# A change to a kernel

A Trainium2 kernel in Tile for eight cores. Each change is traced through the code before it is run; then its result is given, and at the end why.

## The inputs

From the reference program:

~~~python
D_MODEL = 1024
BATCH = 1
SEQ = 256
DEPTH = 2
CHUNK = 64
D_MIX = D_MODEL
CONV_GROUPS = 8
CONV_GROUP_DIM = 64
W_CONV = CONV_GROUPS * CONV_GROUP_DIM
CONV_K = 3
LRU_HEADS = 8
LRU_HEAD_DIM = 64
W_LRU = LRU_HEADS * LRU_HEAD_DIM
LRU_CONV_K = 4
RG_C = 8.0
D_IN_TOT = 3 * W_CONV + 2 * W_LRU
D_FF = 3584
N_EXPERTS = 8
TOP_K = 2
N_DENSE = (DEPTH + 1) // 2
N_MOE = DEPTH // 2
EPS = 1e-6
kernel_name = "hybrid_shortconv_rglru_moe_trunk"
_drawn_inputs = setup_float32
def setup_float32(seed: int = 0) -> dict:
    key = jax.random.key(0)
    ks = jax.random.split(key, 24)
    f32 = jnp.float32
    nrm = lambda k, shape, fan_in: jax.random.normal(k, shape, f32) * (fan_in ** -0.5)
    u = jax.random.uniform(ks[11], (DEPTH, W_LRU), f32, minval=0.9, maxval=0.999)
    a0 = u ** (1.0 / RG_C)
    lam = jnp.log(a0) - jnp.log1p(-a0)
    return {
        "x": jax.random.normal(ks[0], (BATCH, SEQ, D_MODEL), f32),
        "norm_mix": 1.0 + 0.02 * jax.random.normal(ks[1], (DEPTH, D_MODEL), f32),
        "norm_ffn": 1.0 + 0.02 * jax.random.normal(ks[2], (DEPTH, D_MODEL), f32),
        "norm_final": 1.0 + 0.02 * jax.random.normal(ks[3], (D_MODEL,), f32),
        "w_in": nrm(ks[4], (DEPTH, D_MODEL, D_IN_TOT), D_MODEL),
        "conv_w": nrm(ks[5], (DEPTH, CONV_K, W_CONV), CONV_K),
        "lru_conv_w": nrm(ks[6], (DEPTH, LRU_CONV_K, W_LRU), LRU_CONV_K),
        "lru_conv_b": 0.02 * jax.random.normal(ks[7], (DEPTH, W_LRU), f32),
        "lru_wa": nrm(ks[8], (DEPTH, LRU_HEADS, LRU_HEAD_DIM, LRU_HEAD_DIM), LRU_HEAD_DIM),
        "lru_ba": 0.02 * jax.random.normal(ks[9], (DEPTH, W_LRU), f32),
        "lru_wx": nrm(ks[10], (DEPTH, LRU_HEADS, LRU_HEAD_DIM, LRU_HEAD_DIM), LRU_HEAD_DIM),
        "lru_bx": 0.02 * jax.random.normal(ks[12], (DEPTH, W_LRU), f32),
        "lru_lambda": lam,
        "w_out": nrm(ks[13], (DEPTH, D_MIX, D_MODEL), D_MIX),
        "ffn_w_gate": nrm(ks[14], (N_DENSE, D_MODEL, D_FF), D_MODEL),
        "ffn_w_up": nrm(ks[15], (N_DENSE, D_MODEL, D_FF), D_MODEL),
        "ffn_w_down": nrm(ks[16], (N_DENSE, D_FF, D_MODEL), D_FF),
        "w_router": nrm(ks[17], (N_MOE, D_MODEL, N_EXPERTS), D_MODEL),
        "moe_w_gate": nrm(ks[18], (N_MOE, N_EXPERTS, D_MODEL, D_FF), D_MODEL),
        "moe_w_up": nrm(ks[19], (N_MOE, N_EXPERTS, D_MODEL, D_FF), D_MODEL),
        "moe_w_down": nrm(ks[20], (N_MOE, N_EXPERTS, D_FF, D_MODEL), D_FF),
    }
def setup_float32(seed=0):
    import zlib
    import numpy as np
    out = dict(_drawn_inputs(seed))
    spreads = {}
    factors = {'norm_final': 8.996, 'lru_ba': 26.99, 'lru_bx': 8.0}
    for name, (base, spread) in spreads.items():
        noise = np.random.default_rng([zlib.crc32(name.encode()), seed]).standard_normal(out[name].shape)
        drawn = base * np.exp(spread * noise) if base else spread * noise
        out[name] = __import__('jax').numpy.asarray(drawn.astype(out[name].dtype))
    for name, factor in factors.items():
        out[name] = (out[name] * factor).astype(out[name].dtype)
    return out
def setup_inputs():
    return {k: jnp.asarray(v).astype(jnp.bfloat16) for k, v in setup_float32(0).items()}
~~~

## The kernel

This version passes the check below.

~~~python
from contextlib import ExitStack
from concourse import mybir
import concourse.bass as bass
from concourse.masks import make_identity, make_upper_triangular
BF = mybir.dt.bfloat16
FH = mybir.dt.float16
F32 = mybir.dt.float32
U32 = mybir.dt.uint32
I32 = mybir.dt.int32
ALU = mybir.AluOpType
AF = mybir.ActivationFunctionType
AX = mybir.AxisListType
EPS = 1e-6
ET = mybir.EngineType
GROUPS = [list(range(8))]
A = ("core_a", "core_b", "hbm")
def input_shard_spec():
    return {
        "conv_w": (None, None, A),
        "lru_conv_w": (None, None, A),
        "lru_conv_b": (None, A),
        "lru_wa": (None, A, None, None),
        "lru_ba": (None, A),
        "lru_wx": (None, A, None, None),
        "lru_bx": (None, A),
        "lru_lambda": (None, A),
        "ffn_w_gate": (None, None, A),
        "ffn_w_up": (None, None, A),
        "ffn_w_down": (None, A, None),
        "moe_w_gate": (None, A, None, None),
        "moe_w_up": (None, A, None, None),
        "moe_w_down": (None, A, None, None),
    }
def kernel(tc, ins, outs):
    nc = tc.nc
    V, S, G, T = nc.vector, nc.scalar, nc.gpsimd, nc.tensor
    pid = nc.partition_id()
    out = outs[0]
    x = ins["x"]
    with (
        tc.sbuf_pool(name="cst", bufs=1) as cst,
        tc.sbuf_pool(name="wts", bufs=1) as wts,
        tc.sbuf_pool(name="act", bufs=1) as act,
        tc.sbuf_pool(name="rot", bufs=2) as rot,
        tc.psum_pool(name="ps", bufs=4) as ps,
        tc.psum_pool(name="pa", bufs=1) as pa,
        tc.manual_schedule(engines={ET.PE, ET.Activation, ET.DVE, ET.Pool}),
    ):
        S.preload_act_table_set("natural_log_exp_and_others")
        xs = wts.tile([128, 2, 1024], BF, name="xs", tag="md0")
        xsrc = x[0].rearrange("(b p) d -> p b d", p=128)
        for b in range(2):
            nc.sync.dma_start(out=xs[:, b, :], in_=xsrc[:, b, :])
        vr = cst.tile([40, 128], BF, name="vr")
        S.dma_start(out=vr[0:16, :], in_=ins["norm_mix"].rearrange("l (c p) -> (l c) p", p=128))
        wri = cst.tile([128, 2, 2, 64], BF, name="wri")
        sv = cst.tile([32, 128], BF, name="sv")
        V.memset(sv[:], 0.0)
        onb = cst.tile([128, 128], BF, name="onb")
        V.memset(onb[:], 1.0)
        C0, C1 = slice(0, 64), slice(64, 128)
        S.dma_start(out=sv[0:6, C0], in_=ins["conv_w"].rearrange("l j c -> (l j) c"))
        S.dma_start(out=sv[0:8, C1], in_=ins["lru_conv_w"].rearrange("l j c -> (l j) c"))
        idf = cst.tile([128, 128], F32, name="idf")
        make_identity(nc, idf[:])
        idh = cst.tile([128, 128], FH, name="idh")
        V.tensor_copy(idh[:], idf[:])
        idb = cst.tile([128, 128], BF, name="idb")
        V.tensor_copy(idb[:], idf[:])
        G.dma_start(out=sv[8:10, C1], in_=ins["lru_conv_b"][:, :])
        G.dma_start(out=sv[10:12, C0], in_=ins["lru_bx"][:, :])
        G.dma_start(out=sv[10:12, C1], in_=ins["lru_ba"][:, :])
        G.dma_start(out=sv[12:14, C1], in_=ins["lru_lambda"][:, :])
        onk = cst.tile([128, 1], BF, name="onk")
        V.memset(onk[:], 1.0 / 1024)
        oneh = cst.tile([1, 128], FH, name="oneh")
        V.memset(oneh[:], 1.0)
        eps = cst.tile([128, 1], F32, name="eps")
        V.memset(eps[:], EPS)
        io8 = cst.tile([128, 8], F32, name="io8")
        for e in range(8):
            G.memset(io8[:, e:e + 1], float(e))
        tri = cst.tile([128, 128], BF, name="tri")
        make_upper_triangular(nc, tri[:])
        def warm(n):
            pw = ps.tile([128, 128], F32, name="pw", tag="mm")
            for _ in range(n):
                T.matmul(pw[:], lhsT=onb[:], rhs=onb[:], start=True, stop=True)
        onw = cst.tile([128, 256], BF, name="onw")
        G.memset(onw[:], 1.0)
        warm(36)
        own = act.tile([40, 1024], BF, name="own", tag="t2")
        wrt = cst.tile([128, 8, 8], BF, name="wrt")
        mark = cst.tile([1, 16], F32, name="mark")
        gate = []
        def load(out, in_):
            one = nc.sync.dma_start(out=out, in_=in_)
            for g in gate[-1:]:
                tc.add_manual_dep(one.ins, g.ins.name,
                                  mybir.DependencyInfo(mybir.DependencyClass.Sync, mybir.DependencyReason.DATA),
                                  reason="bulk loads follow the exchange")
        win, wo = [], []
        for l in range(2):
            mixw = wts.tile([128, 3584], BF, name="mix%d" % l, tag="mix%d" % l)
            win.append(mixw[:, 0:2560].rearrange("p (k g c) -> p k g c", k=8, g=5))
            wo.append(mixw[:, 2560:3584])
        fgu = wts.tile([128, 8, 896], BF, name="fgu", tag="fgu")
        fd = wts.tile([128, 4, 1024], BF, name="fd", tag="fd")
        def load_mixer(l, put):
            src = ins["w_in"][l].rearrange("(k p) (g c) -> p k g c", p=128, g=5)
            for slot, g in enumerate((0, 4, 2, 3, 1)):
                put(win[l][:, :, slot, :], src[:, :, g, bass.ds(pid * 64, 64)])
                if l == 0 and slot == 2:
                    load(wri[64:128, :, 0, :], ins["lru_wx"].rearrange("l h i j -> (h i) l j"))
                    load(wri[64:128, :, 1, :], ins["lru_wa"].rearrange("l h i j -> (h i) l j"))
            put(wo[l][0:64, :], ins["w_out"][l, bass.ds(pid * 64, 64), :])
            put(wo[l][64:128, :], ins["w_out"][l, bass.ds(pid * 64 + 512, 64), :])
        usrc0 = ins["ffn_w_up"][0].rearrange("(k p) f -> p k f", p=128)
        load(fgu[:, :, 448:512], usrc0[:, :, 384:448])
        load(fd[64:128, 3, :], ins["ffn_w_down"][0, 384:448, :])
        load_mixer(0, load)
        G.dma_start(out=vr[16:32, :], in_=ins["norm_ffn"].rearrange("l (c p) -> (l c) p", p=128))
        G.dma_start(out=vr[32:40, :], in_=ins["norm_final"].rearrange("(c p) -> c p", p=128))
        G.dma_start(out=own[0:32, :], in_=x[0, bass.ds(pid * 32, 32), :])
        G.dma_start(out=own[32:40, :], in_=ins["w_router"][0].rearrange("(c p) e -> c (p e)", p=128))
        load(fgu[:, :, 0:448], ins["ffn_w_gate"][0].rearrange("(k p) f -> p k f", p=128))
        load(fgu[:, :, 512:896], usrc0[:, :, 0:384])
        load(fd[:, 0:3, :], ins["ffn_w_down"][0, 0:384, :].rearrange("(f p) d -> p f d", p=128))
        mg, mu, md = [], [], []
        gsrc = ins["moe_w_gate"][0, 0].rearrange("(k p) f -> p k f", p=128)
        usrc = ins["moe_w_up"][0, 0].rearrange("(k p) f -> p k f", p=128)
        dsrc = ins["moe_w_down"][0, 0].rearrange("(f p) d -> p f d", p=128)
        queue = []
        def put_gu(i):
            for lst, nm, src in ((mg, "mg", gsrc), (mu, "mu", usrc)):
                t = wts.tile([128, 8, 512], BF, name="%s%d" % (nm, i), tag="%s%d" % (nm, i))
                lst.append(t)
                for part in range(4):
                    ks = slice(part * 2, part * 2 + 2)
                    load_q(t[:, ks, :], src[:, ks, i * 512:(i + 1) * 512])
        PIECES = ((0, 4), (4, 2), (6, 2))
        def cell(p, f):
            return (2 * f, 56 + f, 84 + f)[p]
        def at(p, f):
            i, g = divmod(cell(p, f), 16)
            return md[i][:, g * 256:g * 256 + PIECES[p][1] * 128]
        def put_md(i, tg):
            t = wts.tile([128, 4096], BF, name="md%d" % i, tag=tg)
            md.append(t)
            cuts = (0, 8, 16) if i < 6 else (0, 8, 12, 14, 16)
            for a, b in zip(cuts, cuts[1:]):
                g = 16 * i + a
                p = 0 if g < 56 else 1 if g < 84 else 2
                w = 2 if p == 0 else 1
                f, n = (g - cell(p, 0)) // w, (b - a) // w
                if p == 1 and f + n > 28:
                    parts = ((1, f, 28 - f, a), (2, 0, f + n - 28, a + 28 - f))
                else:
                    parts = ((p, f, n, a),)
                for p, f, n, a in parts:
                    c0, nc = PIECES[p]
                    load_q(t[:, a * 256:(a + n * w) * 256].rearrange("p (f c) -> p f c", f=n),
                           dsrc[:, f:f + n, c0 * 128:(c0 + nc) * 128])
        def load_q(o, s):
            queue.append((o, s))
        def release(n):
            for _ in range(min(n, len(queue))):
                load(*queue.pop(0))
        load_mixer(1, load_q)
        for i in range(7):
            put_gu(i)
        put_md(0, "md0")
        put_md(1, "md1")
        release(5)
        pv = ps.tile([128, 16], BF, name="pv", tag="mm")
        T.transpose(pv[:], vr[0:16, :], idb[0:16, 0:16])
        gv = cst.tile([128, 40], F32, name="gv")
        V.tensor_copy(gv[:, 0:16], pv[:])
        ss = act.tile([128, 3], F32, name="ss")
        junk = act.tile([128, 2, 1024], BF, name="junk", tag="rcv")
        xn0 = act.tile([128, 2, 1024], FH, name="xn0", tag="snd")
        xT = act.tile([128, 8, 256], FH, name="xT", tag="hT")
        cv = cst.tile([128, 32], F32, name="cv")
        warm(12)
        pv2 = ps.tile([128, 32], BF, name="pv2", tag="mm")
        pts = [pa.tile([128, 2, 256], FH, name="pt%d" % q, tag="acc%d" % q) for q in range(4)]
        S.activation(junk[:, 0, :], xs[:, 0, :], AF.Square, accum_out=ss[:, 0:1])
        S.activation(ss[:, 0:1], ss[:, 0:1], AF.Ln, scale=1.0 / 1024, bias=eps[:])
        S.activation(ss[:, 0:1], ss[:, 0:1], AF.Exp, scale=-0.5)
        S.activation(junk[:, 1, 0:512], xs[:, 1, 0:512], AF.Square, accum_out=ss[:, 1:2])
        V.tensor_scalar(xn0[:, 0, :], xs[:, 0, :], ss[:, 0:1], None, op0=ALU.mult)
        V.scalar_tensor_tensor(junk[:, 1, 512:], xs[:, 1, 512:], 1.0, xs[:, 1, 512:], op0=ALU.mult, op1=ALU.mult,
                               accum_out=ss[:, 2:3])
        V.tensor_tensor(ss[:, 1:2], ss[:, 1:2], ss[:, 2:3], op=ALU.add)
        S.activation(ss[:, 1:2], ss[:, 1:2], AF.Ln, scale=1.0 / 1024, bias=eps[:])
        S.activation(ss[:, 1:2], ss[:, 1:2], AF.Exp, scale=-0.5)
        for c in range(8):
            T.transpose(pts[c // 2][:, c % 2, 0:128], xn0[:, 0, c * 128:(c + 1) * 128], idh[:])
        warm(18)
        V.tensor_scalar(xn0[:, 1, :], xs[:, 1, :], ss[:, 1:2], None, op0=ALU.mult)
        for c in range(8):
            T.transpose(pts[c // 2][:, c % 2, 128:256], xn0[:, 1, c * 128:(c + 1) * 128], idh[:])
        T.transpose(pv2[:], sv[:], idb[0:32, 0:32])
        for c in range(8):
            if c % 2 == 0:
                V.tensor_scalar(xT[:, c, :], pts[c // 2][:, c % 2, :], gv[:, c:c + 1], None, op0=ALU.mult)
            else:
                S.activation(xT[:, c, :], pts[c // 2][:, c % 2, :], AF.Copy, scale=gv[:, c:c + 1])
            if c == 2:
                V.tensor_copy(cv[:], pv2[:])
        tap = cst.tile([128, 2, 4], F32, name="tap")
        G.memset(tap[:], 0.0)
        lp = cst.tile([128, 6, 2], F32, name="lp")
        tapd = cst.tile([128, 2, 4, 128], BF, name="tapd")
        wf = cst.tile([128, 2, 4, 128], FH, name="wf")
        cbb = cst.tile([128, 2], BF, name="cbb")
        prb = cst.tile([128, 2], F32, name="prb")
        H, L = slice(64, 128), slice(0, 64)
        H, L = slice(64, 128), slice(0, 64)
        def taps(l):
            for j in range(3):
                G.tensor_copy(tap[L, l, j:j + 1], cv[L, l * 3 + 2 - j:l * 3 + 3 - j])
            for j in range(4):
                G.tensor_copy(tap[H, l, j:j + 1], cv[H, l * 4 + 3 - j:l * 4 + 4 - j])
            G.tensor_copy(cbb[H, l:l + 1], cv[H, 8 + l:9 + l])
        def gate_consts(l):
            pb = ps.tile([128, 1], F32, name="pbias%d" % l, tag="mm")
            T.matmul(pb[:], lhsT=wri[H, l, :, :].rearrange("p a b -> p (a b)"), rhs=cbb[H, l:l + 1], start=True, stop=True)
            E = V if l == 0 else G
            for j in range(4):
                E.tensor_scalar(wf[H, l, j, :], wri[H, l, :, :].rearrange("p a b -> p (a b)"),
                                tap[H, l, j:j + 1], None, op0=ALU.mult)
            for j in range(4):
                G.tensor_scalar(tapd[:, l, j, :], idb[:], tap[:, l, j:j + 1], None, op0=ALU.mult)
            V.tensor_tensor(prb[:, l:l + 1], pb[:], cv[:, 10 + l:11 + l], op=ALU.add)
        def decay_consts():
            lam = cv[H, 12:14]
            V.scalar_tensor_tensor(lp[H, 4, :], lam, -1.0, lam, op0=ALU.mult, op1=ALU.max)
            S.activation(lp[H, 4, :], lp[H, 4, :], AF.Exp, scale=-1.0)
            S.activation(lp[H, 4, :], lp[H, 4, :], AF.Ln, bias=1.0)
            V.tensor_scalar(lp[H, 5, :], lam, -1.0, 0.0, op0=ALU.mult, op1=ALU.max)
            V.tensor_tensor(lp[H, 5, :], lp[H, 5, :], lp[H, 4, :], op=ALU.add)
            V.tensor_scalar(lp[H, 2, :], lp[H, 5, :], -8.0, None, op0=ALU.mult)
            V.tensor_scalar(lp[H, 3, :], lp[H, 5, :], -16.0, None, op0=ALU.mult)
        taps(0)
        decay_consts()
        gb = cst.tile([128, 4, 8, 32], BF, name="gb")
        pidf = cst.tile([128, 1], F32, name="pidf")
        io1 = cst.tile([128, 256], BF, name="io1")
        xr = rot.tile([128, 256], F32, name="xr0", tag="xn")
        sqx = act.tile([128, 256], BF, name="sqx", tag="sq")
        own_scale = []
        first = []
        def late_consts():
            first.append(open_step("m0", "f0"))
            pv3 = ps.tile([128, 40], BF, name="pv3", tag="mm")
            T.transpose(pv3[:], vr[:], idb[0:40, 0:40])
            V.tensor_copy(gv[:, 16:40], pv3[:, 16:40])
            po = ps.tile([128, 8, 32], BF, name="po", tag="mm")
            for c in range(8):
                T.transpose(po[:, c, :], own[0:32, c * 128:(c + 1) * 128], idb[0:32, 0:32])
            V.tensor_copy(xr[:], po[:].rearrange("p c t -> p (c t)"))
            pw8 = ps.tile([128, 8, 8], BF, name="pw8", tag="mm")
            wr8 = own[32:40, :].rearrange("c (p e) -> c e p", e=8)
            for e in range(8):
                T.transpose(pw8[:, e, :], wr8[:, e, :], idb[32:40, 32:40])
            V.tensor_copy(wrt[:].rearrange("p c e -> p e c"), pw8[:])
            G.tensor_tensor(sqx[:], xr[:], xr[:], op=ALU.mult)
            warm(44)
            pso = ps.tile([128, 32], F32, name="pso", tag="mm")
            for c in range(8):
                T.matmul(pso[:], lhsT=onb[:], rhs=sqx[:, c * 32:(c + 1) * 32], start=(c == 0), stop=(c == 7))
            own_scale.append(logscale(pso, "own"))
            for w, col in ((0, 16), (1, 8), (2, 24), (3, 32)):
                G.tensor_copy(gb[:, w], gv[:, col:col + 8].unsqueeze(2).to_broadcast([128, 8, 32]))
        def mixer(l, rhs, early=None, after_gates=None, rT=None):
            w = win[l]
            s16 = act.tile([128, 3 + 256], FH, name="s%d" % l, tag="sb")
            V.memset(s16[:, 0:3], 0.0)
            def inp(nm, g0, n, tag):
                pp = pa.tile([64 * n, 256], F32, name="p%s%d" % (nm, l), tag=tag)
                def run(ks):
                    for k in ks:
                        T.matmul(pp[:], lhsT=w[:, k, g0:g0 + n, :].rearrange("p g c -> p (g c)"), rhs=rhs(k),
                                 start=(k == 0), stop=(k == 7))
                return pp, run
            def new(nm, dt=F32):
                return act.tile([128, 256], dt, name="%s%d" % (nm, l), tag=nm)
            lo, hi = range(4), range(4, 8)
            pcg, run_cg = inp("cg", 0, 2, "acc0")
            pvu, run_vu = inp("vu", 2, 2, "acc1")
            run_cg(lo)
            run_vu(lo)
            run_cg(hi)
            gc, gl, sq, cg = new("gc"), new("gl"), new("z"), new("hs")
            bb = gc
            if rT is None:
                S.copy(cg[:], pcg[:])
            else:
                rsb = spread(rT, "m")
                V.tensor_tensor(cg[:], pcg[:], rsb[:], op=ALU.mult)
            V.tensor_scalar(gc[H, :], cg[H, :], -9.0, None, op0=ALU.max)
            S.activation(sq[H, :], gc[H, :], AF.Square, scale=0.044715 ** 0.5)
            if rT is not None:
                V.tensor_tensor(cg[L, :], cg[L, :], rsb[L, :], op=ALU.mult)
            V.scalar_tensor_tensor(gl[H, :], sq[H, :], 1.0, gc[H, :], op0=ALU.add, op1=ALU.mult)
            if early is not None:
                early()
            run_vu(hi)
            if rT is None:
                S.copy(s16[H, 3:], pvu[H, :])
                V.tensor_tensor(s16[L, 3:], pvu[L, :], cg[L, :], op=ALU.mult)
            else:
                V.tensor_tensor(s16[H, 3:], pvu[H, :], rsb[H, :], op=ALU.mult)
                V.tensor_tensor(s16[L, 3:], pvu[L, :], cg[L, :], op=ALU.mult)
            S.activation(gl[H, :], gl[H, :], AF.Exp, scale=-2.0 * 0.7978845608028654)
            S.activation(gl[H, :], gl[H, :], AF.Ln, bias=1.0)
            S.activation(gl[H, :], gl[H, :], AF.Exp, scale=-1.0)
            pb, run_b = inp("b", 4, 1, "acc2")
            run_b(range(8))
            ppre = ps.tile([128, 256], F32, name="ppre%d" % l, tag="mm")
            for j in range(4):
                T.matmul(ppre[:], lhsT=wf[H, l, j, :], rhs=s16[H, 3 - j:259 - j], start=(j == 0), stop=(j == 3))
            pz = pa.tile([128, 256], F32, name="pz%d" % l, tag="acc3")
            for j in range(4):
                T.matmul(pz[:], lhsT=tapd[:, l, j, :], rhs=s16[:, 3 - j:259 - j], start=(j == 0), stop=(j == 3))
            y = new("y", FH)
            tt, aa, a2, iu, hs = new("tt"), new("aa"), new("a2"), new("iu"), new("tt")
            V.tensor_scalar(tt[:], ppre[:], prb[:, l:l + 1], -40.0, op0=ALU.add, op1=ALU.max)
            S.activation(tt[:], tt[:], AF.Exp, scale=-1.0)
            S.activation(tt[:], tt[:], AF.Ln, bias=1.0)
            V.tensor_tensor(gl[H, :], cg[H, :], gl[H, :], op=ALU.mult)
            S.activation(tt[H, :], tt[H, :], AF.Exp, scale=-1.0)
            S.activation(a2[H, :], tt[H, :], AF.Exp, scale=lp[H, 3, l:l + 1])
            S.activation(iu[H, :], tt[L, :], AF.Exp, scale=-1.0)
            if rT is None:
                S.copy(bb[L, :], pb[:])
            else:
                V.tensor_tensor(bb[L, :], pb[:], rsb[L, :], op=ALU.mult)
            V.tensor_scalar(a2[H, :], a2[H, :], -1.0, -1e-18, op0=ALU.add, op1=ALU.min)
            S.activation(a2[H, :], a2[H, :], AF.Ln, scale=-1.0)
            S.activation(a2[H, :], a2[H, :], AF.Exp, scale=0.5)
            S.activation(aa[H, :], tt[H, :], AF.Exp, scale=lp[H, 2, l:l + 1])
            V.scalar_tensor_tensor(iu[H, :], pz[H, :], cv[H, 8 + l:9 + l], iu[H, :], op0=ALU.add, op1=ALU.mult)
            V.tensor_tensor(y[L, :], pz[L, :], bb[L, :], op=ALU.mult)
            if after_gates is not None:
                after_gates()
            warm(8 if l == 0 else 70)
            V.tensor_tensor(iu[H, :], iu[H, :], a2[H, :], op=ALU.mult)
            V.tensor_tensor_scan(hs[H, :], aa[H, :], iu[H, :], 0.0, op0=ALU.mult, op1=ALU.add)
            V.tensor_tensor(y[H, :], hs[H, :], gl[H, :], op=ALU.mult)
            return y
        def send(cc, k, pairs, n, **pat):
            m = len(pairs)
            incs = [cc.remote_dma_broadcast_einops(d, one, remote_sem=cc.sems[k + i], local_sem=cc.sems[k + m], **pat)
                    for i, (d, one) in enumerate(pairs)]
            i = len(gate)
            gate.append(G.memset(mark[:, i:i + 1], 0.0))
            for i, (d, _) in enumerate(pairs):
                cc.wait_inc(cc.sems[k + i], incs[i], acquire=[d])
            release(n)
            return lambda: cc.wait_inc(cc.sems[k + m], m * G.remote_dma_broadcast_local_sem_inc,
                                       acquire_for_writing=[one for _, one in pairs], block_collective=True)
        def partials(pacc, nm):
            snd = act.tile([128, 2, 8, 4, 32], FH, name="snd" + nm, tag="snd")
            for q in range(4):
                v = q // 2
                dst = snd[:, v, :, 2 * (q % 2):2 * (q % 2) + 2, :].rearrange("p s c t -> p c s t")
                src = pacc[q][:].rearrange("p c (s t) -> p c s t", s=8)
                if q % 2 == 0:
                    V.tensor_copy(dst, src)
                else:
                    S.copy(dst, src)
            return snd
        def new_rcv(nm):
            return act.tile([128, 2, 8, 128], FH, name="rcv" + nm, tag="rcv")
        def scatter_sum(cc, rcv, snd, n):
            return send(cc, 0, [(rcv[:, v], snd[:, v].rearrange("p s c t -> p s (c t)")) for v in range(2)], n,
                 rearrange="R P S F -> S P R F")
        def open_step(nm, nxt):
            rcv = new_rcv(nm)
            place = (wts, "mix0") if nxt == "m1" else (act, "hT")
            hT = place[0].tile([128, 2, 8, 128], FH, name="hT" + nxt, tag=place[1])
            rT = act.tile([1, 8, 32], FH, name="rT" + nxt, tag="y" if nxt == "m1" else "rT")
            outs_ = [rcv[:, 0], rcv[:, 1], hT[:, 0], hT[:, 1], rT[:]]
            closing = ExitStack()
            cc = closing.enter_context(tc.collective(replica_groups=GROUPS, shared_outs=outs_, sems=8))
            return cc, rcv, hT, rT, closing
        def step(pacc, xr, sc, nm, nxt, n0, n1, n2, opened=None):
            opened = opened or open_step(nm, nxt)
            cc, rcv, hT, rT, closing = opened
            snd = partials(pacc, nm)
            with closing:
                sent = [scatter_sum(cc, rcv, snd, n0)]
                own = scaled(*sc)
                h, ratio, finish = norm_own(reduce_residual(rcv, xr, nm), nxt, own)
                sent.append(send(cc, 3, [(hT[:, v], h[v][:].rearrange("p c t -> p (c t)")) for v in range(2)], n1,
                                 repeat="R P F -> S P R F"))
                sent.append(send(cc, 6, [(rT[:], ratio[:])], n2, repeat="R P F -> S P R F"))
                for done in sent:
                    done()
            new, xn = finish()
            return hT, rT, new, xn
        def reduce_residual(rcv, xr, nm):
            prs = [ps.tile([128, 128], F32, name="pr%d%s" % (v, nm), tag="mm") for v in range(2)]
            for v in range(2):
                T.matmul(prs[v][:], lhsT=idf[:], rhs=xr[:, v * 128:(v + 1) * 128], start=True, stop=False)
            warm(22)
            for v in range(2):
                for r in range(8):
                    T.matmul(prs[v][:], lhsT=idh[:], rhs=rcv[:, v, r, :], start=False, stop=(r == 7))
            return prs
        def norm_own(prs, nm, old):
            sq = act.tile([128, 256], BF, name="sq" + nm, tag="sq")
            gr, inv = old
            pq = ps.tile([128, 32], F32, name="pq" + nm, tag="mm")
            h = [act.tile([128, 4, 32], FH, name="h%d%s" % (v, nm), tag="h%d" % v) for v in range(2)]
            xn = rot.tile([128, 256], F32, name="xn" + nm, tag="xn")
            for v in range(2):
                if v == 0:
                    warm(4)
                V.tensor_tensor(h[v][:], prs[v][:].rearrange("p (c t) -> p c t", c=4), gr[:, 4 * v:4 * v + 4, :],
                                op=ALU.mult)
                S.activation(sq[:, v * 128:(v + 1) * 128], prs[v][:], AF.Square)
                for c in range(4 * v, 4 * v + 4):
                    T.matmul(pq[:], lhsT=onb[:], rhs=sq[:, c * 32:(c + 1) * 32], start=(c == 0), stop=(c == 7))
            new = logscale(pq, nm)
            rr = act.tile([1, 32], FH, name="rr" + nm, tag="rr")
            V.tensor_tensor(rr[:], new[1][0:1, :], inv[:], op=ALU.mult)
            def finish():
                for v in range(2):
                    V.tensor_copy(xn[:, v * 128:(v + 1) * 128], prs[v][:])
                return new, xn
            return h, rr, finish
        def scaled(gi, nm, old):
            gr = act.tile([128, 8, 32], F32, name="gr" + nm, tag="xg")
            G.tensor_tensor(gr[:], gb[:, gi], old[1][:].unsqueeze(1).to_broadcast([128, 8, 32]), op=ALU.mult)
            inv = act.tile([1, 32], F32, name="inv" + nm, tag="inv")
            S.activation(inv[:], old[0][0:1, :], AF.Exp, scale=0.5)
            return gr, inv
        def logscale(pq, nm):
            ln = rot.tile([128, 32], F32, name="ln" + nm, tag="ln")
            rs = rot.tile([128, 32], F32, name="rs" + nm, tag="rsn")
            S.activation(ln[:], pq[:], AF.Ln, scale=1.0 / 1024, bias=eps[:])
            S.activation(rs[:], ln[:], AF.Exp, scale=-0.5)
            return ln, rs
        def norm_fin(rcv, xr):
            sq = act.tile([128, 8, 4, 32], BF, name="sqo", tag="a2")
            xg = act.tile([128, 8, 32], BF, name="xgo", tag="sb")
            rs = act.tile([128, 1], F32, name="rso")
            fin = act.tile([128, 256], BF, name="fin", tag="y")
            prs = [ps.tile([128, nc * 32], F32, name="pro%d" % p, tag="mm") for p, (c0, nc) in enumerate(PIECES)]
            pq = ps.tile([128, 1], F32, name="pqo", tag="mm")
            for pr, (c0, nc) in zip(prs, PIECES):
                T.matmul(pr[:], lhsT=idf[:], rhs=xr[:, c0 * 32:(c0 + nc) * 32], start=True, stop=False)
            def gather(p):
                c0, nc = PIECES[p]
                for r in range(8):
                    T.matmul(prs[p][:], lhsT=idh[:], rhs=rcv[:, c0 // 4, r, c0 % 4 * 32:(c0 % 4 + nc) * 32], start=False,
                             stop=(r == 7))
            def squares(p):
                c0, nc = PIECES[p]
                pr = prs[p][:].rearrange("p (c t) -> p c t", c=nc)
                S.activation(sq[:, c0:c0 + nc], pr.unsqueeze(2).to_broadcast([128, nc, 4, 32]), AF.Square)
                V.tensor_tensor(xg[:, c0:c0 + nc, :], pr, gb[:, 3, c0:c0 + nc, :], op=ALU.mult)
                for c in range(c0, c0 + nc):
                    T.matmul(pq[:], lhsT=sq[:, c].rearrange("p q t -> p (q t)"), rhs=onk[:], start=(c == 0), stop=(c == 7))
            gather(0)
            gather(1)
            gather(2)
            squares(0)
            squares(1)
            squares(2)
            S.activation(rs[:], pq[:], AF.Ln, bias=eps[:])
            S.activation(rs[:], rs[:], AF.Exp, scale=-0.5)
            pf = [pa.tile([128, 256], BF, name="pf%d" % v, tag="acc%d" % v) for v in range(2)]
            for c in range(8):
                q, d = c // 2, (c % 2) * 128
                T.transpose(pf[c // 4][q * 32:(q + 1) * 32, d:d + 128], xg[:, c, :], idb[:])
            V.tensor_scalar(fin[L, :], pf[0][L, :], rs[L, :], None, op0=ALU.mult)
            S.activation(fin[H, :], pf[1][H, :], AF.Copy, scale=rs[H, :])
            return fin
        def spread(rT, nm):
            pr = ps.tile([128, 256], F32, name="prt" + nm, tag="mm")
            T.matmul(pr[:], lhsT=oneh[:], rhs=rT[:].rearrange("p r t -> p (r t)"), start=True, stop=True)
            rsb = act.tile([128, 256], FH, name="rsb" + nm, tag="rsb")
            S.copy(rsb[:], pr[:])
            return rsb
        def by_k(hT):
            vs = [hT[:, v].rearrange("p r (c t) -> p r c t", c=4) for v in range(2)]
            return lambda k: vs[k // 4][:, :, k % 4, :]
        def proj_out(l, y):
            acc = [pa.tile([128, 2, 256], F32, name="acc%d_%d" % (l, q), tag="acc%d" % q) for q in range(4)]
            for c in range(8):
                T.matmul(acc[c // 2][:, c % 2, :], lhsT=wo[l][:, c * 128:(c + 1) * 128], rhs=y[:], start=True, stop=True)
            return acc
        y = mixer(0, lambda k: xT[:, k, :], lambda: gate_consts(0), late_consts)
        scale0 = own_scale[0]
        acc = proj_out(0, y)
        hT, rT, scale1, x1 = step(acc, xr, (0, "f0", scale0), "m0", "f0", 2, 3, 14, first[0])
        opened = open_step("f0", "m1")
        taps(1)
        V.tensor_tensor_scan(io1[:], onw[:], onw[:], 0.0, op0=ALU.mult, op1=ALU.add)
        V.tensor_copy(pidf[:], io8[:, bass.ds(pid, 1)])
        S.preload_act_table_set("silu_and_others")
        warm(20)
        hk = by_k(hT)
        hid = act.tile([128, 4, 256], FH, name="hid", tag="t2")
        for f in range(3):
            pgu = ps.tile([128, 2, 256], F32, name="pgu%d" % f, tag="mm")
            for ks in (range(4), range(4, 8)):
                for j, c0 in enumerate((0, 512)):
                    for k in ks:
                        T.matmul(pgu[:, j, :], lhsT=fgu[:, k, c0 + f * 128:c0 + (f + 1) * 128], rhs=hk(k),
                                 start=(k == 0 and j == 0), stop=(k == 7), skip_group_check=True)
            if f == 0:
                rsb = spread(rT, "f")
            if f == 1:
                gate_consts(1)
            gm = act.tile([128, 256], FH, name="gm%d" % f, tag=("gc", "z")[f % 2])
            um = act.tile([128, 256], FH, name="um%d" % f, tag=("gl", "hs")[f % 2])
            V.tensor_tensor(gm[:], pgu[:, 0, :], rsb[:], op=ALU.mult)
            V.tensor_tensor(um[:], pgu[:, 1, :], rsb[:], op=ALU.mult)
            S.activation(gm[:], gm[:], AF.Silu)
            V.tensor_tensor(hid[:, f, :], gm[:], um[:], op=ALU.mult)
        pgu = ps.tile([128, 256], F32, name="pgu3", tag="mm")
        for k in range(8):
            T.matmul(pgu[:], lhsT=fgu[:, k, 384:512], rhs=hk(k), start=(k == 0), stop=(k == 7))
        gm = act.tile([128, 256], FH, name="gm3", tag="z")
        th = act.tile([128, 256], FH, name="th3", tag="hs")
        V.tensor_tensor(gm[:], pgu[:], rsb[:], op=ALU.mult)
        S.activation(th[H, :], gm[L, :], AF.Silu)
        V.tensor_tensor(hid[H, 3, :], th[H, :], gm[H, :], op=ALU.mult)
        S.preload_act_table_set("natural_log_exp_and_others")
        acc = [pa.tile([128, 2, 256], F32, name="accf_%d" % q, tag="acc%d" % q) for q in range(4)]
        for f in range(4):
            rows = H if f == 3 else slice(0, 128)
            for c in range(8):
                T.matmul(acc[c // 2][:, c % 2, :], lhsT=fd[rows, f, c * 128:(c + 1) * 128], rhs=hid[rows, f, :],
                         start=(f == 0 and c % 2 == 0), stop=(f == 3), skip_group_check=True)
        hT, rT, scale2, x2 = step(acc, x1, (1, "m1", scale1), "f0", "m1", 2, 3, 13, opened)
        opened = open_step("m1", "e")
        warm(20)
        put_md(2, "fd")
        put_md(3, "mix0")
        y = mixer(1, by_k(hT), rT=rT)
        put_md(4, "mix1")
        hT, rT, _, x3 = step(proj_out(1, y), x2, (2, "e", scale2), "m1", "e", 2, 3, 100, opened)
        S.preload_act_table_set("silu_and_others")
        warm(20)
        hk = by_k(hT)
        plt = ps.tile([8, 256], F32, name="plt", tag="mm")
        for c in range(8):
            T.matmul(plt[:], lhsT=wrt[:, c, :], rhs=hk(c), start=(c == 0), stop=(c == 7))
        prk = ps.tile([128, 2], F32, name="prk", tag="mm")
        for b in range(2):
            T.matmul(prk[:, b:b + 1], lhsT=rT[:].rearrange("p r t -> p (r t)")[:, b * 128:(b + 1) * 128],
                     rhs=oneh[:, 0:1], start=True, stop=True)
        rk = act.tile([128, 2], F32, name="rk")
        hc = act.tile([128, 8, 256], BF, name="hc", tag="rcv")
        hr = [hT[:, v].rearrange("p r (c t) -> p c r t", c=4) for v in range(2)]
        hcr = hc[:].rearrange("p c (r t) -> p c r t", r=8)
        for c0, c1, eng in ((0, 4, S.copy), (6, 8, G.tensor_copy), (4, 6, S.copy)):
            eng(hcr[:, c0:c1], hr[c0 // 4][:, c0 % 4:c0 % 4 + c1 - c0])
        ltT = act.tile([8, 256], F32, name="ltT")
        V.tensor_copy(ltT[:], plt[:])
        V.tensor_copy(rk[:], prk[:])
        pl = ps.tile([128, 2, 8], F32, name="pl", tag="mm")
        for b in range(2):
            T.transpose(pl[:, b, :], ltT[:, b * 128:(b + 1) * 128], idf[0:8, 0:8])
        htok = act.tile([128, 2, 8, 128], BF, name="htok", tag="snd")
        def tok_major(b):
            pth = ps.tile([128, 8, 128], BF, name="pth%d" % b, tag="mm")
            for c in range(8):
                T.transpose(pth[:, c, :], hc[:, c, b * 128:(b + 1) * 128], idb[:])
            for q in range(2):
                S.activation(htok[:, b, 4 * q:4 * q + 4, :], pth[:, 4 * q:4 * q + 4, :], AF.Copy, scale=rk[:, b:b + 1])
        tok_major(0)
        mx = act.tile([128, 2, 8], F32, name="mx")
        ix = act.tile([128, 2, 8], U32, name="ix")
        eq = act.tile([128, 2, 2], F32, name="eq")
        mk = act.tile([128, 2], F32, name="mk")
        mb = act.tile([128, 2], BF, name="mb")
        for b in range(2):
            V.max(mx[:, b, :], pl[:, b, :])
        for b in range(2):
            V.max_index(ix[:, b, :], mx[:, b, :], pl[:, b, :])
        V.tensor_scalar(eq[:], ix[:, :, 0:2], pidf[:], None, op0=ALU.is_equal)
        V.tensor_tensor(mb[:], eq[:, :, 0], eq[:, :, 1], op=ALU.add)
        pp = ps.tile([128, 3], F32, name="pp", tag="mm")
        T.matmul(pp[:, 0:2], lhsT=tri[:], rhs=mb[:], start=True, stop=False, skip_group_check=True)
        T.matmul(pp[:, 1:2], lhsT=onb[:], rhs=mb[:, 0:1], start=False, stop=False, skip_group_check=True)
        T.matmul(pp[:, 2:3], lhsT=onb[:], rhs=mb[:, 0:1], start=False, stop=False, skip_group_check=True)
        T.matmul(pp[:, 2:3], lhsT=onb[:], rhs=mb[:, 1:2], start=False, stop=True, skip_group_check=True)
        tok_major(1)
        V.tensor_tensor(mk[:], eq[:, :, 0], eq[:, :, 1], op=ALU.add)
        warm(8)
        nf = act.tile([128, 1], F32, name="nf")
        ni = act.tile([128, 3], I32, name="ni")
        V.tensor_scalar(ni[:, 0:1], pp[:, 2:3], 1.0, None, op0=ALU.max)
        P = act.tile([128, 2, 256], BF, name="P", tag="aa")
        for b in range(2):
            V.tensor_scalar(P[:, b, :], io1[:], pp[:, b:b + 1], mk[:, b:b + 1], op0=ALU.is_equal, op1=ALU.mult)
        for i, w in ((1, 128.0), (2, 256.0)):
            V.tensor_scalar(nf[:], pp[:, 2:3], 128.5, w - 2.0, op0=ALU.is_gt, op1=ALU.mult)
            V.tensor_scalar(ni[:, i:i + 1], nf[:], 2.0, None, op0=ALU.add)
        dd = act.tile([128, 2], F32, name="dd")
        gt = act.tile([128, 2], F32, name="gt")
        cb = act.tile([128, 2], FH, name="cb")
        def sized(eng, i):
            r = eng.value_load(ni[0:1, i:i + 1], min_val=1, max_val=256)
            sr = eng.shape_register(i)
            eng.move_shape([sr], [[(1, r)]])
            return lambda ap: ap.shape_from_register(sr)
        tn, vn, sn = sized(T, 0), sized(V, 0), sized(S, 0)
        xg = act.tile([128, 8, 256], BF, name="xge", tag="hT")
        for q in range(4):
            pg = pa.tile([128, 2, 256], F32, name="pg%d" % q, tag="acc%d" % q)
            for j in range(2):
                c = q * 2 + j
                for b in range(2):
                    T.matmul(tn(pg[:, j, :]), lhsT=htok[:, b, c, :], rhs=tn(P[:, b, :]), start=(b == 0), stop=(b == 1))
            V.tensor_copy(vn(xg[:, q * 2, :]), vn(pg[:, 0, :]))
            S.activation(sn(xg[:, q * 2 + 1, :]), sn(pg[:, 1, :]), AF.Copy)
        sg = act.tile([128, 2, 256], BF, name="sg", tag="gl")
        up = act.tile([128, 2, 256], BF, name="up", tag="gc")
        G.memset(sg[:], 0.0)
        G.memset(up[:], 0.0)
        eh = wts.tile([128, 28, 256], BF, name="eh", tag="fgu")
        ygT = act.tile([128, 8, 256], BF, name="ygT", tag="snd")
        G.memset(ygT[:], 0.0)
        PT = act.tile([128, 2, 256], BF, name="PT", tag="a2")
        cslot = act.tile([128, 2], F32, name="cslot")
        for f in range(28):
            pgu = ps.tile([128, 2, 256], F32, name="peu%d" % f, tag="mm")
            for j, w in enumerate((mg, mu)):
                for k in range(8):
                    T.matmul(tn(pgu[:, j, :]), lhsT=w[f // 4][:, k, (f % 4) * 128:(f % 4 + 1) * 128], rhs=tn(xg[:, k, :]),
                             start=(k == 0), stop=(k == 7))
            S.activation(sn(sg[:, f % 2, :]), sn(pgu[:, 0, :]), AF.Silu)
            V.tensor_copy(vn(up[:, f % 2, :]), vn(pgu[:, 1, :]))
            V.tensor_tensor(eh[:, f, :], sg[:, f % 2, :], up[:, f % 2, :], op=ALU.mult)
            if f == 3:
                put_md(5, "mg0")
                put_md(6, "mu0")
                release(100)
            if f == 5:
                ppt = ps.tile([128, 2, 256], BF, name="ppt", tag="mm")
                for sl in range(2):
                    for b in range(2):
                        T.transpose(ppt[:, sl, b * 128:(b + 1) * 128], P[:, b, sl * 128:(sl + 1) * 128], idb[:])
                V.tensor_copy(PT[:], ppt[:])
            if f == 7:
                t2, t5 = sized(T, 1), sized(T, 2)
        S.preload_act_table_set("natural_log_exp_and_others")
        V.tensor_tensor(dd[:], mx[:, :, 1], mx[:, :, 0], op=ALU.subtract)
        V.tensor_tensor(dd[:], dd[:], rk[:], op=ALU.mult)
        S.activation(dd[:], dd[:], AF.Exp)
        V.tensor_scalar(gt[:], dd[:], 1.0, None, op0=ALU.add)
        V.reciprocal(gt[:], gt[:])
        V.tensor_tensor(dd[:], dd[:], eq[:, :, 1], op=ALU.mult)
        V.tensor_tensor(dd[:], dd[:], eq[:, :, 0], op=ALU.add)
        V.tensor_tensor(cb[:], dd[:], gt[:], op=ALU.mult)
        v5, s5 = sized(V, 2), sized(S, 2)
        ysl = wts.tile([128, 2, 1024], BF, name="ysl", tag="mg1")
        G.memset(ysl[:, 1, :], 0.0)
        snd = wts.tile([128, 2, 8, 4, 32], FH, name="snde", tag="mg2")
        rcv = new_rcv("e")
        accd = [pa.tile([128, 2, 256], F32, name="accd_%d" % q, tag="acc%d" % q) for q in range(4)]
        def down_ws(p, fs, last, fill=0):
            c0, nc = PIECES[p]
            for f in fs:
                w = at(p, f)
                if fill:
                    warm(fill)
                for c in range(nc):
                    T.matmul(tn(accd[(c0 + c) // 2][:, c % 2, :]), lhsT=w[:, c * 128:(c + 1) * 128], rhs=tn(eh[:, f, :]),
                             start=(f == 0 and c % 2 == 0), stop=(f == last), skip_group_check=True)
        def down_ts(py, p, fs, first, last):
            n = PIECES[p][1] * 64
            for f in fs:
                w = at(p, f)
                for e in range(2):
                    T.matmul(py[e][:], lhsT=eh[:, f, 0:128], rhs=w[:, e * n:(e + 1) * n], start=(f == first),
                             stop=(f == last), skip_group_check=True)
                T.matmul(t5(py[2][:]), lhsT=eh[:, f, 128:256], rhs=t5(w), start=(f == first), stop=(f == last),
                         skip_group_check=True)
        def down_out(p):
            c0, nc = PIECES[p]
            for c in range(c0, c0 + nc):
                src = accd[c // 2][:, c % 2, :]
                if (c // 2 if nc == 4 else 0) % 2 == 0:
                    V.tensor_copy(vn(ygT[:, c, :]), vn(src))
                else:
                    S.activation(sn(ygT[:, c, :]), sn(src), AF.Copy)
        def turn(py, p, first, last):
            c0, nc = PIECES[p]
            for c in range(nc):
                T.matmul(t2(py[2][:, c * 128:(c + 1) * 128]), lhsT=ygT[:, c0 + c, 128:256], rhs=t2(idb[:]),
                         start=(first and c == 0), stop=last, skip_group_check=True)
            for c in range(nc):
                e, o = divmod(c, nc // 2)
                T.matmul(py[e][:, o * 128:(o + 1) * 128], lhsT=ygT[:, c0 + c, 0:128], rhs=idb[:],
                         start=(first and o == 0), stop=last, skip_group_check=True)
        def gated(py, p):
            c0, nc = PIECES[p]
            o, n = c0 * 128, nc * 64
            V.tensor_scalar(ysl[:, 0, o:o + n], py[0][:], cslot[:, 0:1], None, op0=ALU.mult)
            S.activation(ysl[:, 0, o + n:o + 2 * n], py[1][:], AF.Copy, scale=cslot[:, 0:1])
            for b in range(0, nc * 128, 256):
                S.activation(s5(ysl[:, 1, o + b:o + b + 256]), s5(py[2][:, b:b + 256]), AF.Copy, scale=cslot[:, 1:2])
        def scatter(p):
            c0, nc = PIECES[p]
            m = nc // 2
            acc = [ps.tile([128, m, 256], F32, name="sc%d%d" % (p, q), tag="mm") for q in range(2)]
            for c in range(nc):
                q, j = divmod(c, m)
                T.matmul(acc[q][:, j, :], lhsT=ysl[:, 0, (c0 + c) * 128:(c0 + c + 1) * 128],
                         rhs=PT[:, 0, :], start=(j == 0), stop=False, skip_group_check=True)
            for c in range(nc):
                q, j = divmod(c, m)
                for b in (slice(0, 128), slice(128, 256)):
                    T.matmul(t2(acc[q][:, j, b]), lhsT=ysl[:, 1, (c0 + c) * 128:(c0 + c + 1) * 128],
                             rhs=t2(PT[:, 1, b]), start=False, stop=(j == m - 1), skip_group_check=True)
            for q, cp in enumerate((V.tensor_copy, S.copy)):
                cc = c0 + q * m
                cp(snd[:, cc // 4, :, cc % 4:cc % 4 + m, :].rearrange("p s c t -> p c s t"),
                   acc[q][:].rearrange("p c (s t) -> p c s t", s=8))
        def new_py(p, place):
            n = PIECES[p][1] * 64
            py = [place(i, [128, (n, n, 2 * n)[i]], "py%d%d" % (p, i)) for i in range(3)]
            return py
        def in_ps(i, shape, nm):
            return ps.tile(shape, F32, name=nm, tag="mm")
        down_ws(0, range(28), 27)
        down_out(0)
        down_ws(1, range(8), 27)
        pcs = ps.tile([128, 2], F32, name="pcs", tag="mm")
        for sl in range(2):
            for b in range(2):
                T.matmul(pcs[:, sl:sl + 1], lhsT=P[:, b, sl * 128:(sl + 1) * 128], rhs=cb[:, b:b + 1],
                         start=(b == 0), stop=(b == 1))
        V.tensor_copy(cslot[:], pcs[:])
        py = new_py(0, in_ps)
        turn(py, 0, True, True)
        gated(py, 0)
        down_ws(1, range(8, 16), 27, 1)
        scatter(0)
        down_ws(1, range(16, 28), 27, 1)
        down_out(1)
        F1 = 24
        down_ws(2, range(8), F1 - 1, 1)
        py = new_py(1, in_ps)
        turn(py, 1, True, True)
        gated(py, 1)
        down_ws(2, range(8, 12), F1 - 1)
        scatter(1)
        down_ws(2, range(12, F1), F1 - 1)
        down_out(2)
        py = new_py(2, lambda i, shape, nm: pa.tile(shape, F32, name=nm, tag="acc%d" % i))
        down_ts(py, 2, range(F1, 28), F1, -1)
        turn(py, 2, False, True)
        gated(py, 2)
        scatter(2)
        al = act.tile([128, 8, 256], BF, name="al", tag="hT")
        B = (slice(0, 32), slice(32, 64), slice(64, 128))
        with tc.collective(replica_groups=GROUPS, shared_outs=[rcv[:, 0], rcv[:, 1]] + [al[b] for b in B], sems=8) as cc:
            sent = send(cc, 0, [(rcv[:, c // 4, :, c % 4 * 32:(c % 4 + nc) * 32],
                                 snd[:, c // 4, :, c % 4:c % 4 + nc, :].rearrange("p s c t -> p s (c t)"))
                                for c, nc in PIECES], 0, rearrange="R P S F -> S P R F")
            fin = norm_fin(rcv, x3)
            last = send(cc, 4, [(al[b], fin[b, :]) for b in B], 0, repeat="R P F -> S P R F")
            sent()
            last()
        for q in range(4):
            eng = (nc.sync, nc.scalar)[q % 2]
            eng.dma_start(out=out[0, :, q * 256:(q + 1) * 256].rearrange("(r p) d -> p r d", p=32), in_=al[q * 32:(q + 1) * 32])
~~~

## The check

Each version is built for the chip and then run in the instruction-level simulator with its race detector on. The run must end, and the outputs must be finite and agree with the reference within bounds. A version can fail by a data race, a semaphore race, a deadlock, NaN or inf, wrong values, a read of memory that it has not written, or a refusal by the build. The simulator fills memory that was never written with NaN and refuses most reads of bytes that still belong to an earlier tile. Tile gives a tile its slot at its first write; tiles of one tag take their slots in the order in which the code first writes them, while other ready work may be reordered; a deadlock over slots is found when the kernel is built. The race detector takes semaphore waits and drains, with what follows from them, as order. Queue order serves between TensorE's matmuls and transposes, except in the row-tile case below; on another engine it does not order a compute instruction's write after an earlier compute instruction's read, whatever the distance. It also counts as data races, when nothing orders them, two engines on one PSUM bank and 32-partition quadrant, reads included; two matmuls from different row tiles of one tiling mode into one bank and quadrant; and two Pool instructions in which different Q7 cores both read or both write the same 16 partitions, the cores being counted from each operand's start partition. A wait on an engine's compute instruction covers its earlier compute instructions. Most reads of SBUF or PSUM bytes last written under another tensor's name are refused, padding included.

## Change 1, to the kernel above

~~~diff
--- before.py
+++ after.py
@@ -117,7 +117,6 @@
             put(wo[l][64:128, :], ins["w_out"][l, bass.ds(pid * 64 + 512, 64), :])
         usrc0 = ins["ffn_w_up"][0].rearrange("(k p) f -> p k f", p=128)
         load(fgu[:, :, 448:512], usrc0[:, :, 384:448])
-        load(fd[64:128, 3, :], ins["ffn_w_down"][0, 384:448, :])
         load_mixer(0, load)
         G.dma_start(out=vr[16:32, :], in_=ins["norm_ffn"].rearrange("l (c p) -> (l c) p", p=128))
         G.dma_start(out=vr[32:40, :], in_=ins["norm_final"].rearrange("(c p) -> c p", p=128))
@@ -125,6 +124,7 @@
         G.dma_start(out=own[32:40, :], in_=ins["w_router"][0].rearrange("(c p) e -> c (p e)", p=128))
         load(fgu[:, :, 0:448], ins["ffn_w_gate"][0].rearrange("(k p) f -> p k f", p=128))
         load(fgu[:, :, 512:896], usrc0[:, :, 0:384])
+        load(fd[64:128, 3, :], ins["ffn_w_down"][0, 384:448, :])
         load(fd[:, 0:3, :], ins["ffn_w_down"][0, 0:384, :].rearrange("(f p) d -> p f d", p=128))
         mg, mu, md = [], [], []
         gsrc = ins["moe_w_gate"][0, 0].rearrange("(k p) f -> p k f", p=128)
@@ -350,16 +350,17 @@
             V.tensor_tensor_scan(hs[H, :], aa[H, :], iu[H, :], 0.0, op0=ALU.mult, op1=ALU.add)
             V.tensor_tensor(y[H, :], hs[H, :], gl[H, :], op=ALU.mult)
             return y
-        def send(cc, k, pairs, n, **pat):
+        def send(cc, k, pairs, n, local=None, **pat):
             m = len(pairs)
-            incs = [cc.remote_dma_broadcast_einops(d, one, remote_sem=cc.sems[k + i], local_sem=cc.sems[k + m], **pat)
+            local = k + m if local is None else local
+            incs = [cc.remote_dma_broadcast_einops(d, one, remote_sem=cc.sems[k + i], local_sem=cc.sems[local], **pat)
                     for i, (d, one) in enumerate(pairs)]
             i = len(gate)
             gate.append(G.memset(mark[:, i:i + 1], 0.0))
             for i, (d, _) in enumerate(pairs):
                 cc.wait_inc(cc.sems[k + i], incs[i], acquire=[d])
             release(n)
-            return lambda: cc.wait_inc(cc.sems[k + m], m * G.remote_dma_broadcast_local_sem_inc,
+            return lambda: cc.wait_inc(cc.sems[local], m * G.remote_dma_broadcast_local_sem_inc,
                                        acquire_for_writing=[one for _, one in pairs], block_collective=True)
         def partials(pacc, nm):
             snd = act.tile([128, 2, 8, 4, 32], FH, name="snd" + nm, tag="snd")
@@ -451,10 +452,9 @@
             fin = act.tile([128, 256], BF, name="fin", tag="y")
             prs = [ps.tile([128, nc * 32], F32, name="pro%d" % p, tag="mm") for p, (c0, nc) in enumerate(PIECES)]
             pq = ps.tile([128, 1], F32, name="pqo", tag="mm")
-            for pr, (c0, nc) in zip(prs, PIECES):
-                T.matmul(pr[:], lhsT=idf[:], rhs=xr[:, c0 * 32:(c0 + nc) * 32], start=True, stop=False)
             def gather(p):
                 c0, nc = PIECES[p]
+                T.matmul(prs[p][:], lhsT=idf[:], rhs=xr[:, c0 * 32:(c0 + nc) * 32], start=True, stop=False)
                 for r in range(8):
                     T.matmul(prs[p][:], lhsT=idh[:], rhs=rcv[:, c0 // 4, r, c0 % 4 * 32:(c0 % 4 + nc) * 32], start=False,
                              stop=(r == 7))
@@ -503,7 +503,7 @@
         V.tensor_tensor_scan(io1[:], onw[:], onw[:], 0.0, op0=ALU.mult, op1=ALU.add)
         V.tensor_copy(pidf[:], io8[:, bass.ds(pid, 1)])
         S.preload_act_table_set("silu_and_others")
-        warm(20)
+        warm(6)
         hk = by_k(hT)
         hid = act.tile([128, 4, 256], FH, name="hid", tag="t2")
         for f in range(3):
@@ -540,14 +540,14 @@
                          start=(f == 0 and c % 2 == 0), stop=(f == 3), skip_group_check=True)
         hT, rT, scale2, x2 = step(acc, x1, (1, "m1", scale1), "f0", "m1", 2, 3, 13, opened)
         opened = open_step("m1", "e")
-        warm(20)
+        warm(9)
         put_md(2, "fd")
         put_md(3, "mix0")
         y = mixer(1, by_k(hT), rT=rT)
         put_md(4, "mix1")
         hT, rT, _, x3 = step(proj_out(1, y), x2, (2, "e", scale2), "m1", "e", 2, 3, 100, opened)
         S.preload_act_table_set("silu_and_others")
-        warm(20)
+        warm(9)
         hk = by_k(hT)
         plt = ps.tile([8, 256], F32, name="plt", tag="mm")
         for c in range(8):
@@ -763,15 +763,16 @@
         gated(py, 2)
         scatter(2)
         al = act.tile([128, 8, 256], BF, name="al", tag="hT")
-        B = (slice(0, 32), slice(32, 64), slice(64, 128))
+        B = [slice(q * 32, q * 32 + 32) for q in range(4)]
         with tc.collective(replica_groups=GROUPS, shared_outs=[rcv[:, 0], rcv[:, 1]] + [al[b] for b in B], sems=8) as cc:
-            sent = send(cc, 0, [(rcv[:, c // 4, :, c % 4 * 32:(c % 4 + nc) * 32],
+            send(cc, 0, [(rcv[:, c // 4, :, c % 4 * 32:(c % 4 + nc) * 32],
                                  snd[:, c // 4, :, c % 4:c % 4 + nc, :].rearrange("p s c t -> p s (c t)"))
-                                for c, nc in PIECES], 0, rearrange="R P S F -> S P R F")
+                                for c, nc in PIECES], 0, 7, rearrange="R P S F -> S P R F")
             fin = norm_fin(rcv, x3)
-            last = send(cc, 4, [(al[b], fin[b, :]) for b in B], 0, repeat="R P F -> S P R F")
-            sent()
-            last()
+            send(cc, 3, [(al[b], fin[b, :]) for b in B], 0, 7, repeat="R P F -> S P R F")
+            sources = [snd[:, h] for h in range(2)] + [fin[b, :] for b in B]
+            cc.wait_inc(cc.sems[7], (len(PIECES) + len(B)) * G.remote_dma_broadcast_local_sem_inc,
+                        acquire_for_writing=sources, block_collective=True)
         for q in range(4):
             eng = (nc.sync, nc.scalar)[q % 2]
             eng.dma_start(out=out[0, :, q * 256:(q + 1) * 256].rearrange("(r p) d -> p r d", p=32), in_=al[q * 32:(q + 1) * 32])
~~~

### Trace

1. The hunks, in order.
 - Load order: the DMA into `fd[64:128, 3, :]` moves from before `load_mixer(0, load)` to just before the load of `fd[:, 0:3, :]`. It touches tile `fd`, tag `fd`, and the sync queue.
 - `send`: a new parameter `local=None` picks the local semaphore. It touches `cc.sems[...]` and the returned lambda.
 - `norm_fin`: the three `idf` matmuls on `xr` move into `gather(p)`. They touch PSUM tiles `pro0..2`, tag `mm`.
 - `warm(20)` becomes 6, 9 and 9 at three places. It touches PSUM tile `pw`, tag `mm`.
 - Last collective: `B` becomes four slices of 32 partitions; the sends use remote semaphores 0..2 and 3..6 with local semaphore 7; one wait replaces two.

2. Load order. Does anything read `fd[H, 3, :]` before its new place? The reader is `lhsT=fd[rows, f, ...]` with `rows = H if f == 3`, far later in the dense layer. The writer is still `load(fd[64:128, 3, :], ...)`, with the same source rows 384:448, under the same tile. Rows 0:64 of column 3 are written by neither version and are not read, because `rows` is H there. `gate` is empty at both places, so `gate[-1:]` adds no dependency either way. The first write of `fd` comes later in the code, but it is still the first tile of its tag; `put_md(2, "fd")` comes after the dense down projection. The two `fd` DMAs write disjoint columns, 3 and 0:3.

3. `send` in the nine calls from `step`. `local = k + m if local is None else local` gives, for k=0, m=2: 2; for k=3, m=2: 5; for k=6, m=1: 7. These are the former values `k + m`. The lambda captures `local` of that call's own frame, so a later call does not alter it. The positional order is `cc, k, pairs, n, local`; `scatter_sum` passes `n` and a keyword `rearrange`, which falls into `pat`. Nothing changes for the three earlier exchanges.

4. `norm_fin` names. The deleted loop bound `c0`, `nc` and `pr` in the body of `norm_fin`. Does any remaining line of that body use them? `prs = [...]` binds its own in the comprehension; `gather` and `squares` assign `c0, nc = PIECES[p]`, and `squares` assigns `pr`. The later lines use `pq`, `rs`, `pf`, `xg`, with `c` from their own loop. No name is left unbound. The kernel's own `nc`, used in `(nc.sync, nc.scalar)`, is not reassigned by comprehensions or nested functions.

5. `norm_fin` values. In `gather(0)`, `pro0` is [128,128]: `xr[:, 0:128]` with `start=True`, then r=0..7 from `rcv[:, 0, r, 0:128]`, with stop at r=7. In `gather(1)`, `xr[:, 128:192]` goes with `rcv[:, 1, r, 0:64]`; in `gather(2)`, `xr[:, 192:256]` with `rcv[:, 1, r, 64:128]`. Could one group's start clear another group's bits? The Trainium skill's PSUM page says a first matmul clears bits over its whole 2 KiB bank. Each `pro` tile is its own tile of `mm`, padded to a bank, so `pro1`'s start cannot touch `pro0`. The sums have the same terms in the same order within each bank.

6. Slots of `mm`, four buffers. The order of first writes was `pro0, pro1, pro2, pqo`; now it is `pro0` (gather 0), `pro1`, `pro2`, then `pqo` in `squares(0)`. The order is the same. The tiles before are `sc20` and `sc21` of `scatter(2)`, whose readers are the copies into `snd`. Those copies come before the send and depend on nothing in `norm_fin`. So the third and fourth slots come free, and no cycle appears. The `idf` matmul for `pro0` may run before `rcv` arrives; the others now queue behind the receive, which only delays them.

7. `warm`. Each call still makes one `pw` tile and writes it with `start=True, stop=True` n times; n is 6 or 9 rather than 20, and never 0. Did any ordering rest on the count? The slot wait sits on the first matmul and the release follows the last, and a tile is consumed from the tag either way. The results are unread. The order between the neighbouring matmuls is not given by the duration of the filler.

8. Last collective, semaphore indices. First send: k=0, m=3 pairs, remote `sems[0]`, `[1]`, `[2]`, local `sems[7]`. Second: k=3, m=4 pairs, remote `sems[3]`, `[4]`, `[5]`, `[6]`, local `sems[7]`. Together 0..7, with `sems=8`. Before, the local semaphore 3 belonged to the first send; now 3 is remote for `al[0:32]` only, and nothing of the first send increments it. Each remote semaphore has one wait, `cc.wait_inc(cc.sems[k + i], incs[i], acquire=[d])`.

9. Semaphore 7 is shared by two batches. Can its wait be met by the wrong increments? The increments are three from the scatter and four from the final broadcast, each `remote_dma_broadcast_local_sem_inc`. The only wait asks for `(len(PIECES) + len(B))` = 3 + 4 = 7 times that amount, the whole total. Both returned lambdas are dropped, so no wait for a partial count of 3 exists. The DMA page of the Trainium skill warns of a wait for a partial count being filled by another DMA in flight; here no subset of increments reaches the value, so every broadcast must have made its local increments. That closes the semaphore race.

10. The waits dropped with `sent()` and `last()`. Their work was to release `snd` and `fin` as sources and to block the collective. The new call lists `snd[:, 0]`, `snd[:, 1]` and four `fin[b, :]`. The scatter sources are halves (v=0, c 0:4), (v=1, c 0:2), (v=1, c 2:4); their union is exactly the two halves listed. `fin` is covered by 0:32, 32:64, 64:96, 96:128. No instruction writes `snd` or `fin` between the first broadcast and that wait. In the old code too `sent()` came after the second send, so nothing inside `norm_fin` relied on it.

11. The four slices. `al[b]` is [32, 8, 256] and `fin[b, :]` is [32, 256], for starts 0, 32, 64, 96; the pattern `R P F -> S P R F` has P=32. The slices are disjoint and fill 128 partitions, so `shared_outs` still covers all of `al`. `fin[L, :]` is written by the Vector engine and `fin[H, :]` by the Scalar engine; slices 64:96 and 96:128 both read H, and Tile orders the broadcasts after that activation. The output DMAs read `al[q*32:(q+1)*32]`, each now matching one acquired slice; before, q=2 and q=3 read one acquired slice of 64.

12. Pool side. `gate.append(G.memset(mark[:, i:i + 1], 0.0))` uses one column per send: nine from the steps plus two, index 10 at most, within 16. The count of sends is unchanged. `release(0)` does nothing. One more broadcast is issued with half the rows in each of the last two; the printed lines give no descriptor limit for it, and its total data is the same.

13. Weighing. The load move, the filler counts and the matmul move keep their data and slots. The riskiest new access is the shared local semaphore 7, closed by the single wait for `(len(PIECES) + len(B))` increments; next comes the renumbered remote range 3..6, closed by local 7 in both calls. What the builder does with a merged acquire over two tiles is not printed, which leaves some doubt. The forecast is that the version passes.

Verdict before the run: it passes the check (chance of passing: 88 in 100).

### Result

The version passed the check.

## Why change 1 passed

A near version failed with a semaphore race:

~~~text
concourse.bass_interp.WorkerRaceCondition: Worker process crashed during simulation: 1 (exit code 1), 2 (exit code 1), 3 (exit code 1), 4 (exit code 1), 5 (exit code 1), 6 (exit code 1), 7 (exit code 1), 8 (exit code 1)
Worker 1 raised bass_rust.SemaphoreRace: Pool (I-2524) waits for semaphore $108 collective_7_88 >= 96, which can be met by Pool (I-2444) (incremented it to 64), Pool (I-2445) (incremented it to 80), Pool (I-2446) (incremented it to 96) and also by Pool (I-2515) (incremented it to 128), Pool (I-2516) (incremented it to 144), Pool (I-2517) (incremented it to 160): on hardware the wait may pass after either.
[cut]
~~~

From that version to this one:

~~~diff
--- before.py
+++ after.py
@@ -766,11 +766,12 @@
         B = [slice(q * 32, q * 32 + 32) for q in range(4)]
         with tc.collective(replica_groups=GROUPS, shared_outs=[rcv[:, 0], rcv[:, 1]] + [al[b] for b in B], sems=8) as cc:
-            sent = send(cc, 0, [(rcv[:, c // 4, :, c % 4 * 32:(c % 4 + nc) * 32],
+            send(cc, 0, [(rcv[:, c // 4, :, c % 4 * 32:(c % 4 + nc) * 32],
                                  snd[:, c // 4, :, c % 4:c % 4 + nc, :].rearrange("p s c t -> p s (c t)"))
                                 for c, nc in PIECES], 0, 7, rearrange="R P S F -> S P R F")
             fin = norm_fin(rcv, x3)
-            last = send(cc, 3, [(al[b], fin[b, :]) for b in B], 0, 7, repeat="R P F -> S P R F")
-            sent()
-            last()
+            send(cc, 3, [(al[b], fin[b, :]) for b in B], 0, 7, repeat="R P F -> S P R F")
+            sources = [snd[:, h] for h in range(2)] + [fin[b, :] for b in B]
+            cc.wait_inc(cc.sems[7], (len(PIECES) + len(B)) * G.remote_dma_broadcast_local_sem_inc,
+                        acquire_for_writing=sources, block_collective=True)
         for q in range(4):
             eng = (nc.sync, nc.scalar)[q % 2]
~~~

The change could most easily have broken at `cc.sems[7]`, which now takes the local increments of both batches. The near version kept `sent()` and `last()`. `sent()` waits for `m * G.remote_dma_broadcast_local_sem_inc` with m=3. The message shows this as `>= 96` and the increments in steps of 16, so one broadcast counts 16 and the semaphore stood at 48 before these three. It names I-2444, I-2445 and I-2446, which reach 64, 80 and 96 (likely the scatter). It also names I-2515, I-2516 and I-2517, which reach 128, 144 and 160 (likely the final broadcast). The final broadcast is sent after the scatter's receives, but nothing orders the first batch's local increments before the second's, so the second batch's increments can fill 96 while a scatter source is still being read.

In the passing version `(len(PIECES) + len(B))` is 3 + 4 = 7, so the only wait asks for 7 times 16 = 112, the whole total. No smaller part of the increments reaches it. The wait's `sources` cover both halves of `snd` and all of `fin`, which are the buffers the two waits released. Receivers keep separate remote semaphores 0..2 and 3..6.

The deciding rule is in the message: a wait that different increments can meet is a race, when those it did not count are ordered neither after it nor after those it counted. The DMA page of the Trainium skill gives the same warning for two DMAs in flight that share one semaphore.

The trace in hindsight. The forecast was right, and step 9 decided it: "3 + 4 = 7 times that amount, the whole total", with both returned lambdas dropped. The near version's run confirms the danger that step closes, since its wait for 3 of the 7 is the one refused. Steps 8 and 10 complete the case with the index ranges 0..2, 3..6 and 7 and with the released sources. One sentence of step 10 is false: `norm_fin` does write `fin` between the first broadcast, which is the scatter, and the wait. It does no harm, because `fin` is a source of the second batch only and is written before that batch is sent; for `snd` the sentence holds. The doubt in step 13 about "a merged acquire over two tiles" rested on a line not printed; the pass settles it for the builder and the simulator only. The chip was not run.

To carry over. When two batches of broadcasts in one collective are put on a single local semaphore, check that no wait asks for less than the sum of all increments that are ordered neither after it nor after the increments it counts, and that the source lists of the waits cover every batch.
